# A change to a kernel

A Trainium2 kernel in raw Bass. Each change is traced through the code before it is run; then its result is given, and at the end why.

## The inputs

From the reference program:

~~~python
D_MODEL = 1024
BATCH = 1
SEQ = 512
DEPTH = 1
MIX_WIDTH = D_MODEL
CONV_WIDTH = MIX_WIDTH // 2
CONV_GROUPS = 8
CONV_K = 3
MLSTM_HEADS = 4
MLSTM_V_DIM = (MIX_WIDTH - CONV_WIDTH) // MLSTM_HEADS
MLSTM_QK_DIM = MLSTM_V_DIM // 2
CHUNK = 128
D_FF = 2816
FFN_RESIDUAL_SCALE = 0.5
EPS = 1e-6
NEG_INF = -1e30
IN_SIZES = (CONV_WIDTH, CONV_WIDTH, CONV_WIDTH,
            MLSTM_HEADS * MLSTM_QK_DIM, MLSTM_HEADS * MLSTM_QK_DIM,
            MLSTM_HEADS * MLSTM_V_DIM, MLSTM_HEADS * MLSTM_V_DIM,
            2 * MLSTM_HEADS, 2 * MLSTM_HEADS)
W_IN_COLS = sum(IN_SIZES)
N_HEADS = 16
HEAD_DIM = D_MODEL // N_HEADS
D_ATTN = N_HEADS * HEAD_DIM
BLOCK_Q = 128
SB_SCALE = HEAD_DIM ** -0.5
POOL_WINDOWS = (2, 4, 8, 16)
N_POOL_GROUPS = len(POOL_WINDOWS)
D_POOL = D_MODEL
POOL_GROUP_DIM = D_POOL // N_POOL_GROUPS
SPLITS = (D_ATTN, D_ATTN, D_ATTN, D_ATTN, D_POOL, D_POOL, D_MODEL, D_MODEL)
IN_COLS = sum(SPLITS)
_drawn_inputs = setup_inputs
def setup_inputs(seed=0):
    out = dict(first_inputs(seed))
    for name, value in second_inputs(seed + 1).items():
        if name != "x":
            out[name + "_2"] = value
    return out
def setup_inputs(seed=0):
    import zlib
    import numpy as np
    out = dict(_drawn_inputs(seed))
    spreads = {}
    factors = {'conv_b': 4.475,
     'gate_i_bias': 8.0,
     'mlstm_norm': 3.189,
     'norm_ffn2_post': 3.614,
     'norm_gain_2': 8.0,
     'b_ada_2': 8.0,
     'pool_scale_2': 8.0}
    for name, (base, spread) in spreads.items():
        noise = np.random.default_rng([zlib.crc32(name.encode()), seed]).standard_normal(out[name].shape)
        drawn = base * np.exp(spread * noise) if base else spread * noise
        out[name] = __import__('jax').numpy.asarray(drawn.astype(out[name].dtype))
    for name, factor in factors.items():
        out[name] = (out[name] * factor).astype(out[name].dtype)
    return out
~~~

## The kernel

This version passes the check below. Parts that the changes do not touch are left out, as marked.

~~~python
import concourse.bass as bass
from concourse import mybir
from contextlib import ExitStack
fp32 = mybir.dt.float32
f32r = mybir.dt.float32r
bf16 = mybir.dt.bfloat16
ALU = mybir.AluOpType
ACT = mybir.ActivationFunctionType
AX = mybir.AxisListType
P = 128
T = 512
TB = T // P
D = 1024
KD = D // P
FF = 2816
KF = FF // P
SLOT = 2048
CB = SLOT // KD
EPS = 1e-6
NEG = -1e30
ORDER = [7, 6, 4, 0, 1, 2, 3, 5]
HEADS = 4
DK = 64
DV = 128
CONV = 512
QO, KO, VO, OO, GO = 3 * CONV, 3 * CONV + 256, 3 * CONV + 512, 3 * CONV + 1024, 3 * CONV + 1536
PAIRS = 8
WINDOWS = (2, 4, 8, 16)
ZSCALE = 0.125
NFI = 2 * FF // CB
NFO = KF // 2
S_F1I = 0
S_F1O = S_F1I + NFI
S_MIX = S_F1O + NFO
S_MO = S_MIX + 12
S_F2I = S_MO + 4
S_F2O = S_F2I + NFI
S_ATT = S_F2O + NFO
S_POOL = S_ATT + 2 * PAIRS
S_FIN = S_POOL + 9
S_OUT = S_FIN + 16
S_END = S_OUT + 4
POOL_ORDER = [("u", 0), ("u", 1), ("z", 0), ("u", 2), ("z", 1), ("u", 3), ("z", 2), ("z", 3)]
# ... lines 44 to 58 stand in the diff
                    4: [("mm", 1, 0, 0), ("S", 1, 1, 0), ("div", 1, 0, 0)], 5: [("S", 1, 1, 1)], 6: [("mm", 1, 0, 1), ("S", 1, 1, 2), ("div", 1, 0, 1)],
                    7: [("S", 1, 1, 3), ("prep", 1, 1, 0)]}),
         (0, "bg", {0: [("prep", 1, 1, 1), ("weigh", 1, 1, 0)], 1: [("weigh", 1, 1, 1)], 3: [("mm", 1, 1, 0), ("div", 1, 1, 0)],
                    4: [("conv", 0)], 6: [("mm", 1, 1, 1), ("div", 1, 1, 1), ("hn", 1, 0)], 7: [("hn", 1, 1)]}),
         (1, "o", {2: [("hx", 1, 0), ("hx", 1, 1)], 6: [("hy", 1, 0)], 7: [("hy", 1, 1)]}),
         (1, "cg", {0: [("hz", 1, 0)], 1: [("hz", 1, 1)], 2: [("split", 0)], 4: [("split", 1)]}),
         (1, "hc", {}),
         (1, "bg", {0: [("conv", 1)]})]
WORK = {}
# ... lines 68 to 74 stand in the diff
ATT_PE = {0: [("Q", 0, 0), ("Q", 0, 1), ("PV", 1), ("V",)], 1: [("Q", 0, 2)], 2: [("Q", 0, 3)], 4: [("T", 0, 0), ("Q", 1, 0)],
          5: [("T", 0, 1)], 7: [("Q", 1, 1), ("T", 0, 2), ("Q", 1, 2)], 8: [("T", 0, 3)], 9: [("Q", 1, 3)],
          10: [("PV", 0), ("T", 1, 0)], 12: [("T", 1, 1)], 13: [("T", 1, 2)], 15: [("T", 1, 3)]}
ATT_ACT = {0: [("v2",), ("Q", 0, 0), ("sum", 1), ("Q", 0, 1), ("hi", 0, 0), ("V",)], 1: [("Q", 0, 2)], 2: [("Q", 0, 3), ("gah",)],
           4: [("T", 0, 0), ("hi", 0, 1), ("Q", 1, 0)], 5: [("T", 0, 1)], 7: [("T", 0, 2), ("sz",), ("Q", 1, 1)],
           8: [("T", 0, 3), ("Q", 1, 2)], 9: [("Q", 1, 3), ("k own",), ("hi", 1, 0)], 10: [("T", 1, 0), ("hi", 1, 1)],
           12: [("T", 1, 1), ("q own",), ("sum", 0)], 13: [("T", 1, 2), ("k other",)], 15: [("T", 1, 3)]}
ATT_DVE = {0: [("Q", 0, 0), ("sum", 1), ("gate",), ("Q", 0, 1), ("lo", 0, 0), ("V",)], 1: [("Q", 0, 2)],
           4: [("T", 0, 0), ("Q", 0, 3)], 5: [("T", 0, 1), ("lo", 0, 1), ("Q", 1, 0)], 7: [("T", 0, 2), ("zs",), ("Q", 1, 1)],
           8: [("T", 0, 3), ("Q", 1, 2)], 9: [("Q", 1, 3), ("gal",)], 10: [("T", 1, 0), ("lo", 1, 0)],
           12: [("T", 1, 1), ("k low",), ("sum", 0)], 13: [("T", 1, 2), ("q low",)], 15: [("T", 1, 3), ("lo", 1, 1)]}
ATT_LATE = ("PV", 1), ("sum", 1), ("gate",), ("gah",), ("gal",)
class Chain:
    def __init__(self, engine, sem):
        self.engine, self.sem, self.base, self.n, self.i, self.per = engine, sem, 0, 0, None, 0
    def enter(self, i, per, start=0):
        self.base, self.n, self.i, self.per = self.base + self.n - start * per, 0, i, per
    def leave(self, end):
        assert self.n == self.per, self.n
        self.base, self.n, self.i = self.base + end * self.per, 0, None
    def link(self, instruction):
        self.n += 1
        at = self.base + self.n
        if self.i is not None:
            at = self.i * self.per + at
        instruction.then_inc(self.sem, 1)
        self.engine.wait_ge(self.sem, at)
def program(nc, a, out):
    with ExitStack() as ctx:
        keep = ctx
        def sb(name, shape, dt=fp32, where=None):
            return (where or keep).enter_context(nc.sbuf_tensor(name, shape, dt))
        def sem(name):
            return ctx.enter_context(nc.semaphore(name))
# ... lines 109 to 120 left out
        ident = sb("ident", [P, P])
# ... lines 122 to 134 left out
        cT = sb("cT", [P, 2, TB, 64])
# ... lines 136 to 152 left out
        with ExitStack() as phase:
# ... lines 154 to 161 left out
            Mb = sb("Mb", [P, 4, T], where=phase)
            mrow = sb("mrow", [64, T], where=phase)
# ... lines 164 to 206 left out
                zb = sb("zb", [P, KD, T], where=inner)
                uS = sb("uS", [P, 2, T], where=inner)
                p1 = sb("p1", [P, 2, T], where=inner)
            mg = sb("mg", [P, KD, T], where=phase)
            sm = sb("sm", [P, 2, T], where=phase)
            sn = sb("sn", [P, 2, T], where=phase)
        sb2, m1, p2, m2, sz = tt, tt, sq, sq, h7
        pvl, v2 = acc, rstd
        ps = ctx.enter_context(nc.psum_tensor("ps", [P, 8, T], fp32))
        raw_full = [sem(f"raw_full{i}") for i in range(2)]
        hi_done, lo_done, hi_front = sem("hi_done"), sem("lo_done"), sem("hi_front")
        raw_first, hi_first, lo_first = sem("raw_first"), sem("hi_first"), sem("lo_first")
        slot_used = sem("slot_used")
        x_in, par_in = [sem(f"x_in{b}") for b in range(TB)], sem("par_in")
        gates_in = sem("gates_in")
        const_done, par_cols, par_ready = sem("const_done"), sem("par_cols"), sem("par_ready")
        xt_mm = sem("xt_mm")
        x_ready = sem("x_ready")
        x_act = sem("x_act")
        x_odd = sem("x_odd")
        sq_done, acc_step, sum_done = sem("sq_done"), sem("acc_step"), sem("sum_done")
        var_done, rstd_done, rb_done = sem("var_done"), sem("rstd_done"), sem("rb_done")
        bank_done = sem("bank_done")
        gt_done, ut_done = sem("gt_done"), sem("ut_done")
        t_done, ah_done, a_ready = sem("t_done"), sem("ah_done"), sem("a_ready")
        silu_done, hid_ready = sem("silu_done"), sem("hid_ready")
        rhi_done, rlo_done = sem("rhi_done"), sem("rlo_done")
        h7_done = sem("h7_done")
        sc_done, ada_in, ada_step, ada_mm, mod_done = sem("sc_done"), sem("ada_in"), sem("ada_step"), sem("ada_mm"), sem("mod_done")
        act_self, dve_self, pool_self = sem("act_self"), sem("dve_self"), sem("pool_self")
        gpad, gw_hi, gw_lo, gate_mm = sem("gpad"), sem("gw_hi"), sem("gw_lo"), sem("gate_mm")
        edges = sem("edges")
        z_done, abs_done, ln_done, rows_done, erow_done = sem("z_done"), sem("abs_done"), sem("ln_done"), sem("rows_done"), sem("erow_done")
# ... lines 240 to 245 stand in the diff
        att_init = sem("att_init")
        vp_done = sem("vp_done")
        pv_low, pv_sum = sem("pv_low"), sem("pv_sum")
        q_mm, sig_done, w_done, t_mm, thi_done, tlo_done = sem("q_mm"), sem("sig_done"), sem("w_done"), sem("t_mm"), sem("thi_done"), sem("tlo_done")
        v_mm, vhi_done, vlo_done, pv_mm, ga_done, gah_done, gal_done = sem("v_mm"), sem("vhi_done"), sem("vlo_done"), sem("pv_mm"), sem("ga_done"), sem("gah_done"), sem("gal_done")
        qe_done, ke_done, ve_done, sz_done, zs_done = sem("qe_done"), sem("ke_done"), sem("ve_done"), sem("sz_done"), sem("zs_done")
        u_in, zsig, zb_done, d_done, dhi_done, dlo_done = sem("u_in"), sem("zsig"), sem("zb_done"), sem("d_done"), sem("dhi_done"), sem("dlo_done")
        pw_mm, yb_t, ybh_done, ybl_done = sem("pw_mm"), sem("yb_t"), sem("ybh_done"), sem("ybl_done")
        sm_done, m_done, mg_done = sem("sm_done"), sem("m_done"), sem("mg_done")
        ot_mm, ota_done, otv_done, out_done = sem("ot_mm"), sem("ota_done"), sem("otv_done"), sem("out_done")
        vectors = [("norm_ffn1_pre", 8), ("norm_ffn1_post", 8), ("norm_mix_pre", 8), ("norm_mix_post", 8),
                   ("norm_ffn2_pre", 8), ("norm_ffn2_post", 8), ("norm_gain_2", 8), ("final_gain_2", 8),
                   ("c_2", 8), ("b_ada_2", 24), ("pool_scale_2", 8), ("conv_w", 12), ("conv_b", 4), ("mlstm_norm", 4)]
        col, n_par = {}, 0
        for name, rows in vectors:
            col[name] = n_par
            n_par += rows
        def pcol(name, k):
            return par[:, col[name] + k:col[name] + k + 1]
        def load_vectors(engine, names, loaded):
            for name, rows in names:
                at = col[name]
                engine.dma_start(par_rows[at:at + rows, :], flat(a[name]).rearrange("(r p) -> r p", p=P)).then_inc(loaded, 16)
        def flat(ap):
            n = len(ap.shape)
            letters = " ".join("abc"[:n])
            return ap if n == 1 else ap.rearrange(f"{letters} -> ({letters})")
        def wview(name):
            w = a[name]
            w = w.rearrange("o r c -> (o r) c") if len(w.shape) == 3 else w
            return w.rearrange("(k p) c -> p k c", p=P)
        W1I, W1O = wview("w_ffn1_in"), wview("w_ffn1_out")
        W2I, W2O = wview("w_ffn2_in"), wview("w_ffn2_out")
        WMI, WMO = wview("w_mix_in"), wview("w_mix_out")
        WHI, WHO = wview("w_in_2"), wview("w_out_2")
        WBA, WBB = wview("w_branch_a_2"), wview("w_branch_b_2")
        WAD = wview("w_ada_2")
        PWV = a["pool_w_2"].rearrange("o g (k p) c -> p (o g k) c", p=P)
        evacuated = {slot: (pf_done, n) for slot, n in MIX_READ.items()}
        R_F1, R_MO, R_F2, R_OUT = 0, NFO, NFO + 4, 2 * NFO + 4
        def whole(o, last, j):
            return (bank_done, 7 * o + j + 1) if j < 7 else (slot_used, last + 1)
        X_DVE = 5
        FIRST, OTHER = slice(SLOT // 2, SLOT), slice(0, SLOT // 2)
        XB = {0: 0, 1: X_DVE, 2: X_DVE + 8, 3: X_DVE + 16, 4: X_DVE + 20}
        ACC = {stage: 6 * stage - 3 * (stage > 6) for stage in range(8)}
        T_OF = {1: 0, 3: 1, 5: 2, 6: 3, 7: 4}
        OUT_ORDER = ORDER[1:] + ORDER[:1]
        OUT_ACT, OUT_DVE = [4, 1, 7], [2, 3, 5, 0, 6]
        def span(direction, b):
            return (b * P, T) if direction == 0 else (0, (b + 1) * P)
        def gc_at(i):
            return i * (i + 1) // 2 * P + i
        def wt_of(i):
            return Wt[:, i * (i + 1) // 2 * P:(i + 1) * (i + 2) // 2 * P]
# ... lines 301 to 306 stand in the diff
            for b in range(TB):
                sp.dma_start(xtok[:, b, :], a["x"][0, b * P:(b + 1) * P, :]).then_inc(x_in[b], 16)
            load_vectors(sp, vectors[9:], par_in)
            def load(n, source):
                w = raw[n % 2][:, :].rearrange("p (k c) -> p k c", k=source.shape[1])
                sp.dma_start(w, source).then_inc(raw_full[n % 2], 16)
            def load_two(n, left, right):
                w = raw[n % 2][:, :].rearrange("p (k c) -> p k c", k=KD)
                sp.dma_start(w[:, :, 0:P], left).then_inc(raw_full[n % 2], 16)
                sp.dma_start(w[:, :, P:2 * P], right).then_inc(raw_full[n % 2], 16)
            def ffn(base_in, w_in, base_out, w_out):
                if base_in:
                    sp.wait_ge(lo_done, base_in - 1)
                    load(base_in, w_in[:, :, 0:CB])
                else:
                    w = raw[0][:, :].rearrange("p (k c) -> p k c", k=KD)
                    sp.dma_start(w[:, KD // 2:KD, :], w_in[:, KD // 2:KD, 0:CB]).then_inc(raw_first, 16)
                    sp.dma_start(w[:, 0:KD // 2, :], w_in[:, 0:KD // 2, 0:CB]).then_inc(raw_full[0], 16)
                if base_in:
                    sp.wait_ge(lo_done, base_in)
                load(base_in + 1, w_in[:, :, FF:FF + CB])
                with sp.Fori(1, NFI // 2) as i:
                    gate, up = sp.snap(i * CB), sp.snap(i * CB + FF)
                    sp.wait_ge(lo_done, i * 2 + (base_in - 1))
                    load(base_in, w_in[:, :, bass.ds(gate, CB)])
                    sp.wait_ge(lo_done, i * 2 + base_in)
                    load(base_in + 1, w_in[:, :, bass.ds(up, CB)])
                with sp.Fori(0, NFO // 2) as i:
                    chunk = [sp.snap(i * 4), sp.snap(i * 4 + 2)]
                    for j in range(2):
                        sp.wait_ge(lo_done, i * 2 + (base_out + j - 1))
                        load(base_out + j, w_out[:, bass.ds(chunk[j], 2), :])
                sp.wait_ge(lo_done, base_out + NFO - 2)
                load(base_out + NFO - 1, w_out[:, 2 * (NFO - 1):2 * NFO, :])
            ffn(S_F1I, W1I, S_F1O, W1O)
            for j, (p, kind, _) in enumerate(MIXER):
# ... lines 343 to 346 left out
                else:
                    c0 = {"v": VO, "o": OO, "cg": CONV, "hc": 2 * CONV, "bg": 0}[kind] + CB * p
# ... lines 349 to 387 left out
        def _(pool):
# ... lines 389 to 391 left out
            nc.gpsimd.memset(ident[:], 0.0)
# ... lines 393 to 399 left out
            for m in (ident, identb):
# ... lines 401 to 414 left out
            def add_squares(stage):
                for j in range(1, 7):
                    pool.wait_ge(sq_done, 8 * stage + j + 1)
                    if j == 1 and stage:
                        pool.wait_ge(sum_done, stage)
                    if j > 1:
                        pool.wait_ge(acc_step, ACC[stage] + j - 1)
                    nc.gpsimd.tensor_tensor(acc[:], sq[:, 0, :] if j == 1 else acc[:], sq[:, j % 2, :], ALU.add).then_inc(acc_step, 1)
            def add_residual(stage, x_stage):
                for j, k in list(enumerate(ORDER))[1:]:
                    pool.wait_ge(t_done, 8 * T_OF[stage] + j + 1)
                    nc.gpsimd.tensor_tensor(xT[:, k, :], tt[:, j % 2, :], xT[:, k, :], ALU.add).then_inc(x_ready, 1)
            add_squares(0)
            pool.wait_ge(sc_done, 1)
            with pool.Fori(0, 3 * KD) as j:
                chain.enter(j, 3)
                pool.dma_start(ada_raw[:, :, :], WAD[:, :, bass.ds(j * P, P)]).then_inc(ada_in, 16)
                pool.wait_ge(ada_in, j * 16 + 16)
                chain.link(nc.gpsimd.tensor_tensor(ada_raw[:, :, :], ada_raw[:, :, :],
                                                   sc[:, :].unsqueeze(2).to_broadcast([P, KD, P]), ALU.mult))
                chain.link(nc.gpsimd.tensor_tensor(ada_raw[:, 0:4, :], ada_raw[:, 0:4, :], ada_raw[:, 4:8, :], ALU.add))
                chain.link(nc.gpsimd.tensor_tensor(ada_raw[:, 0:2, :], ada_raw[:, 0:2, :], ada_raw[:, 2:4, :], ALU.add))
                nc.gpsimd.tensor_tensor(ada[:, bass.ds(j * P, P)], ada_raw[:, 0, :], ada_raw[:, 1, :],
                                        ALU.add).then_inc(ada_step, 1)
                pool.wait_ge(ada_step, j + 1)
            chain.leave(3 * KD)
            pool.wait_ge(rlo_done, 2)
            nc.gpsimd.memset(gh[:].bitcast(fp32), 0.0)
            nc.gpsimd.memset(gl[:].bitcast(fp32), 0.0).then_inc(gpad, 1)
            add_residual(1, 1)
            pool.wait_ge(slot_used, S_MIX)
            nc.gpsimd.memset(ql[:].bitcast(fp32), 0.0)
            nc.gpsimd.memset(vS[:, :, :, P:P + 1], 1.0)
# ... lines 448 to 453 stand in the diff
            nc.gpsimd.memset(kl[:].bitcast(fp32), 0.0)
            for i in range(TB):
                last = nc.gpsimd.memset(Gc[:, gc_at(i + 1) - 1:gc_at(i + 1)], 1.0)
            last.then_inc(att_init, 1)
            for j in range(1, KD, 2):
                k = ORDER[j]
                pool.wait_ge(t_done, 8 * T_OF[5] + j + 1)
                nc.gpsimd.tensor_tensor(xT[:, k, :], tt[:, j % 2, :], xT[:, k, :], ALU.add).then_inc(x_odd, 1)
            add_squares(7)
        @block.scalar
        def _(act):
            chain = Chain(act, act_self)
            load_vectors(act, vectors[:9], par_in)
            def hi(n, i=0):
                step = landed[n] - landed[n - 2] if n >= 2 else 16
                act.wait_ge(raw_full[n % 2], i * step + landed[n])
                if n >= 2:
                    act.wait_ge(slot_used, i * 2 + (n - 1))
                nc.scalar.activation(wh[n % 2][:], raw[n % 2][:], ACT.Copy).then_inc(hi_done, 1)
            def squares(stage, ready, banks=False):
                for j, k in enumerate(ORDER):
                    ready(j, k)
                    if stage == 6:
                        target = sq6(j)
                    elif j >= 2:
                        act.wait_ge(acc_step, ACC[stage] + max(1, j - 2))
                    elif stage:
                        act.wait_ge(*((acc_step, ACC[stage]) if j == 0 else (sum_done, stage)))
                    if stage != 6:
                        target = sq[:, j % 2, :]
                    source = xT[:, k, :] if not banks else ps[:, k, :] if k < 7 else h7[:]
                    nc.scalar.activation(target, source, ACT.Square).then_inc(sq_done, 1)
            def root(stage):
# ... lines 487 to 549 left out
            def other_half():
                act.wait_ge(raw_full[0], landed[0])
                nc.scalar.activation(wh[0][:, OTHER], raw[0][:, OTHER], ACT.Copy).then_inc(hi_done, 1)
            scaled_hi(0, 0, "norm_ffn1_pre", between=other_half)
            hi(1)
            squares(0, lambda j, k: None)
            nc.scalar.activation(sc[:], par[:, col["c_2"]:col["c_2"] + KD], ACT.Silu).then_inc(sc_done, 1)
            act.wait_ge(const_done, 1)
            load_root(3)
            ffn(0, 0, S_F1I, S_F1O)
            act.wait_ge(gpad, 1)
            act.wait_ge(gates_in, 16 * 5)
            for q in range(4):
                last = nc.scalar.activation(gh[:, :, 32 * q:32 * q + HEADS], gw[:, :, HEADS * q:HEADS * q + HEADS], ACT.Copy)
            last.then_inc(gw_hi, 1)
            post_norm(1, 0, S_MIX - 1)
            scaled_hi(1, 1, "norm_mix_pre")
            squares(2, lambda j, k: None)
            hi(S_MIX + 1)
            def from_work(step, target, view=None):
                act.wait_ge(wk_mm, WORK[step])
                source = ps[:, 4 + WORK[step] % 2, :]
                nc.scalar.activation(target, source if view is None else view(source), ACT.Copy).then_inc(wk_free, 1)
            def mixer_step(kind, *step):
                if kind == "spread":
                    root(2)
                elif kind == "rows" and step[0] == 0:
                    act.wait_ge(zr_done, 1)
                    nc.scalar.activation(zrow, zrow, ACT.Identity, bias=gbias[:]).then_inc(z_done, 1)
                    act.wait_ge(abs_done, 1)
                    chain.link(nc.scalar.activation(lrow, lrow, ACT.Exp))
                    nc.scalar.activation(lrow, lrow, ACT.Ln, bias=1.0).then_inc(ln_done, 1)
                elif kind == "rows" and step[0] == 2:
                    act.wait_ge(rows_done, 1)
# ... lines 584 to 592 stand in the diff
                elif kind == "vt":
                    act.wait_ge(u_mm, 4 * step[0])
                    from_work((kind, *step), vS[:, step[1], :, 0:P], lambda s: s.rearrange("p (b d) -> p b d", d=P))
                elif kind == "prep":
                    p, h, d = step
                    u, row = 4 * p + 2 * h + d, 32 * d + 2 * p + h
# ... lines 599 to 604 stand in the diff
                        if t1 > t0:
                            nc.scalar.activation(E[:, u % 2, b, t0:t1], Mb[:, 2 * h + d, t0:t1], ACT.Exp, bias=bias, scale=-1.0)
                        last = nc.scalar.activation(E[:, u % 2, b, b * P:(b + 1) * P], dg[:, b, :], ACT.Exp, bias=bias)
                    last.then_inc(E_done, 1)
                elif kind == "hn":
                    head = 2 * step[0] + step[1]
                    act.wait_ge(hr_done, head + 1)
                    nc.scalar.activation(h4[:, head, :], h4[:, head, :], ACT.Sqrt).then_inc(hsr_done, 1)
                elif kind == "hy":
                    from_work((kind, *step), tt[:, step[1], :])
                elif kind == "split":
                    unit = MIX_OUT[step[0]]
                    act.wait_ge(u_mm, 8)
                    act.wait_ge(*(evacuated[0, "bg"] if step[0] == 0 else (y_done, 2)))
                    nc.scalar.activation(yh[:, step[0], :, :], y_unit[unit], ACT.Copy).then_inc(rhi_done, 1)
            for n, (p, what, during) in enumerate(MIXER):
                b = 2 * (n % 2)
                for k in range(KD):
                    if k == 3 and n and MIXER[n - 1][1] != "qk":
                        hi(S_MIX + n + 1)
                    for step in during.get(k, ()):
                        mixer_step(*step)
                if what == "qk":
                    hi(S_MIX + n + 2)
                    act.wait_ge(*evacuated[p, what])
                    for h in range(2):
                        last = nc.scalar.activation(k2m[HALF[h], h, :], kS[HALF[h], :], ACT.Copy)
                        nc.scalar.activation(q2m[HALF[h], h, :], qS[HALF[h], :], ACT.Copy)
                    last = nc.scalar.activation(q2m[HALF[1], 0, :], qS[HALF[0], :], ACT.Copy)
                    last = nc.scalar.activation(q2m[HALF[0], 1, :], qS[HALF[1], :], ACT.Copy)
                    last.then_inc(qk_hi, 1)
                elif what == "o":
                    act.wait_ge(*evacuated[p, what])
                    nc.scalar.activation(sgo[:, 2 * p:2 * p + 2, :], sgo[:, 2 * p:2 * p + 2, :], ACT.Sigmoid).then_inc(so_done, 1)
# ... lines 639 to 821 left out
        def _(dve):
# ... lines 823 to 895 left out
            def ffn(f, stage, base_in, base_out):
                r2 = rstd[:].unsqueeze(1).to_broadcast([P, 2, T])
# ... lines 898 to 931 left out
            for j, k in enumerate(ORDER[:X_DVE]):
                dve.wait_ge(xt_mm, j + 1)
                nc.vector.tensor_copy(xT[:, k, :], ps[:, k, :]).then_inc(x_ready, 1)
                if j == 1:
                    dve.wait_ge(xt_mm, KD + 1)
                    chain.link(nc.vector.tensor_copy(par[:, 0:n_par], ps[:, 7, 0:n_par]))
                    for name in ("norm_ffn1_post", "norm_ffn2_post"):
                        cols = par[:, col[name]:col[name] + KD]
                        last = nc.vector.tensor_scalar(cols, cols, 0.5, None, ALU.mult)
# ... lines 941 to 950 left out
            for q in range(4):
                cols = slice(32 * q, 32 * q + HEADS)
                last = nc.vector.tensor_tensor(gl[:, :, cols], gw[:, :, HEADS * q:HEADS * q + HEADS],
                                               gh[:, :, cols].bitcast(fp32), ALU.subtract)
            last.then_inc(gw_lo, 1)
            post_norm(1, 0, S_MIX - 1, "norm_ffn1_post", 1, after=lambda j: scaled_lo(j, 1, "norm_mix_pre"))
            lo(S_MIX + 1)
            def mixer_step(kind, *step):
                if kind == "ada" and step[0] == 7:
                    dve.wait_ge(ada_mm, 1)
                    chain.link(nc.vector.tensor_tensor(mod[:], ps[:, 7, 0:24], par[:, col["b_ada_2"]:col["b_ada_2"] + 24], ALU.add))
                    chain.link(nc.vector.tensor_scalar(gmod[:], mod[:, 8:16], 1.0, None, ALU.add))
                    nc.vector.tensor_tensor(gmod[:], gmod[:], par[:, col["norm_gain_2"]:col["norm_gain_2"] + 8], ALU.mult).then_inc(mod_done, 1)
                elif kind == "spread":
                    variance(2, 4)
                    chain.link(nc.vector.tensor_copy(rstd[:], ps[:, 4, :]))
                    chain.link(nc.vector.tensor_tensor(rsq, rstd[:], rstd[:], ALU.mult))
                elif kind == "rows" and step[0] == 0:
                    dve.wait_ge(gate_mm, 1)
                    nc.vector.tensor_tensor(zrow, ps[:, 6, :], rstd[:], ALU.mult).then_inc(zr_done, 1)
                    dve.wait_ge(z_done, 1)
                    nc.vector.scalar_tensor_tensor(lrow, zrow, -1.0, zrow, ALU.mult, ALU.min).then_inc(abs_done, 1)
                elif kind == "rows" and step[0] == 1:
                    dve.wait_ge(ln_done, 1)
                    chain.link(nc.vector.scalar_tensor_tensor(frow, zrow[64:128, :], 0.0, lrow[64:128, :], ALU.min, ALU.subtract))
                    f, r = slice(0, 32), slice(32, 64)
                    zeros = zero1[0:32, :].to_broadcast([32, T])
                    zeros_r = zero1[32:64, :].to_broadcast([32, T])
                    nc.vector.tensor_tensor_scan(brow[f, :], frow[f, :], zeros, 0.0, ALU.add, ALU.add)
                    chain.link(nc.vector.tensor_tensor_scan(brow[r, ::-1], frow[r, ::-1], zeros_r, 0.0, ALU.add, ALU.add))
                    chain.link(nc.vector.tensor_tensor(crow, zrow[0:64, :], brow, ALU.subtract))
                    nc.vector.tensor_tensor_scan(mrow[f, :], crow[f, :], crow[f, :], NEG, ALU.max, ALU.max)
                    chain.link(nc.vector.tensor_tensor_scan(mrow[r, ::-1], crow[r, ::-1], crow[r, ::-1], NEG, ALU.max, ALU.max))
                    chain.link(nc.vector.scalar_tensor_tensor(erow[:], brow, -1.0, mrow[:], ALU.mult, ALU.subtract))
                    nc.vector.tensor_scalar(erow[:], erow[:], 88.0, None, ALU.min).then_inc(rows_done, 1)
# ... lines 986 to 992 stand in the diff
                                                   mask[:].unsqueeze(1).to_broadcast([P, TB, P]), ALU.mult, ALU.add).then_inc(dg_done, 1)
                elif kind == "weigh":
                    p, h, d = step
                    u = 4 * p + 2 * h + d
                    dve.wait_ge(E_done, u + 1)
                    dve.wait_ge(wk_free, WORK["S", p, h, TB - 1])
                    for b in range(TB):
                        t0, t1 = span(d, b)
                        last = nc.vector.tensor_tensor(E[:, u % 2, b, t0:t1], E[:, u % 2, b, t0:t1], Sx[:, b, t0:t1], ALU.mult)
                    last.then_inc(p_ready, 1)
                elif kind == "div":
                    p, h, d = step
                    u, row = 4 * p + 2 * h + d, 32 * d + 2 * p + h
                    dve.wait_ge(u_mm, u + 1)
                    blocks = ps[:, 6:8, 0:2 * (DV + 1)].rearrange("p w (b d) -> p w b d", d=DV + 1)
                    den, numer = blocks[:, :, :, DV], blocks[:, :, :, 0:DV]
                    each = d4[:].unsqueeze(3).to_broadcast([P, 2, 2, DV])
                    chain.link(nc.vector.tensor_tensor(d4[:], den, cT[:, 1, :, row].rearrange("p (w b) -> p w b", w=2), ALU.max))
                    chain.link(nc.vector.scalar_tensor_tensor(d4[:], den, -1.0, d4[:], ALU.mult, ALU.max))
                    chain.link(nc.vector.reciprocal(d4[:], d4[:]))
                    target = hs[:, h, :].rearrange("p (w b d) -> p w b d", w=2, d=DV)
                    if d == 0:
                        nc.vector.tensor_tensor(target, numer, each, ALU.mult).then_inc(h_done, 1)
                    else:
                        chain.link(nc.vector.tensor_tensor(dt_[:].rearrange("p (w b d) -> p w b d", w=2, d=DV), numer, each, ALU.mult))
                        nc.vector.tensor_tensor(hs[:, h, :], hs[:, h, :], dt_[:], ALU.add).then_inc(h_done, 1)
                    dve.wait_ge(h_done, u + 1)
                elif kind == "hn":
                    p, h = step
                    mean = h4[:, 2 * p + h, :]
                    chain.link(nc.vector.tensor_tensor(dt_[:], hs[:, h, :], hs[:, h, :], ALU.mult))
                    chain.link(nc.vector.tensor_reduce(mean, dt_[:].rearrange("p (b d) -> p b d", d=DV), AX.X, ALU.add))
                    chain.link(nc.vector.tensor_scalar(mean, mean, 1.0 / DV, EPS, ALU.mult, ALU.add))
                    nc.vector.reciprocal(mean, mean).then_inc(hr_done, 1)
                elif kind == "hx":
# ... lines 1028 to 1031 left out
                    nc.vector.tensor_tensor(target, target, h4[:, head, :].unsqueeze(2).to_broadcast([P, TB, DV]), ALU.mult).then_inc(hn_done, 1)
                elif kind == "hz":
                    p, h = step
                    head = 2 * p + h
                    dve.wait_ge(wk_free, WORK["hy", p, h])
# ... lines 1037 to 1039 left out
                elif kind == "conv":
                    p = step[0]
                    dve.wait_ge(*evacuated[p, "hc"])
                    dve.wait_ge(wk_free, WORK["S", 1, 1, TB - 1])
# ... lines 1044 to 1051 left out
                    chain.link(nc.vector.tensor_tensor(ct[:], ct[:], rstd[:].unsqueeze(1).to_broadcast([P, 2, T]), ALU.mult))
# ... lines 1053 to 1057 left out
            for n, (p, what, during) in enumerate(MIXER):
# ... lines 1059 to 1065 left out
                sums, r2 = ps[:, b:b + 2, :], rstd[:].unsqueeze(1).to_broadcast([P, 2, T])
                if what == "qk":
                    if p:
                        dve.wait_ge(wk_free, WORK["S", 0, 1, TB - 1])
# ... lines 1070 to 1079 left out
                elif what == "v":
                    if p:
                        dve.wait_ge(wk_free, WORK["vt", 0, 1])
# ... lines 1083 to 1085 left out
                elif what == "cg":
                    if p:
                        dve.wait_ge(*evacuated[0, "hc"])
                    nc.vector.tensor_tensor(cgS[:], sums, rsq.unsqueeze(1).to_broadcast([P, 2, T]), ALU.mult).then_inc(pf_done, 1)
                elif what == "hc":
                    dve.wait_ge(*evacuated[p, "cg"])
# ... lines 1092 to 1111 left out
            def att_step(step, r):
                kind, h = step[0], step[1] if len(step) > 1 else 0
                if kind == "Q":
# ... lines 1115 to 1118 left out
                    chain.link(nc.vector.tensor_tensor_scan(Gc[:, at:at + n][:, ::-1], g1[:, idx % 2, 0:n][:, ::-1],
                                                            zero1[:].to_broadcast([P, n]), 1.0, ALU.mult, ALU.add))
# ... lines 1121 to 1202 left out
            def pooled(g):
# ... lines 1204 to 1212 left out
                chain.link(nc.vector.tensor_tensor(target[:, :, 0:w], source[:, :, 0:w],
                                                   invc[:, g, 0:w].unsqueeze(1).to_broadcast([P, 2, w]), ALU.mult))
# ... lines 1215 to 1307 left out
            for n in OUT_DVE:
                dve.wait_ge(ot_mm, n + 1)
                k = OUT_ORDER[n]
                nc.vector.tensor_tensor(outS[:, :, k * P:(k + 1) * P], ps[:, k, :].rearrange("p (b d) -> p b d", d=P),
                                        r4[:].unsqueeze(2).to_broadcast([P, TB, P]), ALU.mult).then_inc(otv_done, 1)
        @block.tensor
        def _(pe):
# ... lines 1315 to 1374 left out
            def spread(stage, bank):
                pe.wait_ge(rstd_done, stage + 1)
                for b in range(TB):
                    last = nc.tensor.transpose(ps[:, bank, b * P:(b + 1) * P], r4[:, b:b + 1].to_broadcast([P, P]), ident[:])
# ... lines 1379 to 1416 left out
            for b in range(TB):
                pe.wait_ge(x_in[b], 16)
                for k in ORDER:
                    last = nc.tensor.transpose(ps[:, k, b * P:(b + 1) * P], xtok[:, b, k * P:(k + 1) * P], ident[:])
                    if b == TB - 1:
                        last.then_inc(xt_mm, 1)
            pe.wait_ge(par_in, 16 * len(vectors))
            pe.wait_ge(x_ready, 1)
            nc.tensor.transpose(ps[:, 7, 0:n_par], par_rows[0:n_par, :], ident[0:n_par, 0:n_par]).then_inc(xt_mm, 1)
            ffn(0, 0, 0, S_F1I, S_F1O, 0)
            def use_work(*step):
                if WORK[step] > 2:
                    pe.wait_ge(wk_free, WORK[step] - 2)
                return ps[:, 4 + WORK[step] % 2, :]
            def mixer_step(kind, *step):
                if kind == "gates":
                    pe.wait_ge(gw_lo, 1)
                    pe.wait_ge(t_done, 8 * T_OF[1] + 2)
                    for j, k in enumerate(ORDER):
                        pe.wait_ge(a_ready, 8 * 1 + j + 1)
                        last = three(ps[:, 6, :], (gh[:, k, :], gl[:, k, :]), (ah[:, k, :], al[:, k, :]), j == 0, j == KD - 1)
                    last.then_inc(gate_mm, 1)
                elif kind == "ada":
                    pe.wait_ge(ada_step, 3 * KD)
                    for j in range(3 * step[0], 3 * step[0] + 3):
                        last = nc.tensor.matmul(ps[:, 7, j:j + 1], ada[:, j * P:(j + 1) * P], ones[:, 0:1], start=True, stop=True)
                    if step[0] == 7:
                        last.then_inc(ada_mm, 1)
                elif kind == "sums":
                    sums(2, 4)
                elif kind == "spread":
                    spread(2, 4)
                elif kind == "cols":
                    pe.wait_ge(erow_done, 1)
                    bank = use_work(kind)
                    for w, source in enumerate((crow, erow)):
                        for b in range(TB):
# ... lines 1454 to 1465 stand in the diff
                    pe.wait_ge(edges, 1)
                    bank, at = use_work(kind, *step), slice(b * P, (b + 1) * P)
                    nc.tensor.matmul(bank, k2m[:, h, at], q2m[:, h, :], start=True, stop=False)
                    nc.tensor.matmul(bank, k2m[:, h, at], ql[:, h, :], start=False, stop=True).then_inc(wk_mm, 1)
                elif kind == "vt":
                    p, h = step
                    pe.wait_ge(*evacuated[p, "v"])
                    bank = use_work(kind, *step)
                    for b in range(TB):
                        last = nc.tensor.transpose(bank[:, b * P:(b + 1) * P], vT[:, h, b * P:(b + 1) * P], ident[:])
                    last.then_inc(wk_mm, 1)
                elif kind == "mm":
                    p, h, d = step
                    u = 4 * p + 2 * h + d
                    pe.wait_ge(p_ready, u + 1)
                    pe.wait_ge(wk_free, WORK["vt", p, h])
                    pe.wait_ge(mod_done, 1)
                    pe.wait_ge(h_done, u)
                    pe.wait_ge(edges, 1)
                    for w in range(2):
                        seen = [(t, b) for t in (2 * w, 2 * w + 1) for b in (range(t + 1) if d == 0 else range(t, TB))]
                        for j, (t, b) in enumerate(seen):
                            at = (t - 2 * w) * (DV + 1)
                            last = nc.tensor.matmul(ps[:, 6 + w, at:at + DV + 1], E[:, u % 2, b, t * P:(t + 1) * P], vS[:, h, b, :],
                                                    start=j == 0, stop=j == len(seen) - 1)
                    last.then_inc(u_mm, 1)
                elif kind == "hy":
                    p, h = step
                    pe.wait_ge(hn_done, 2 * p + h + 1)
                    bank = use_work(kind, *step)
                    for b in range(TB):
                        last = nc.tensor.transpose(bank[:, b * P:(b + 1) * P], hs[:, h, b * P:(b + 1) * P], ident[:])
                    last.then_inc(wk_mm, 1)
# ... lines 1499 to 1505 left out
            def free(c):
                if c == 4:
                    pe.wait_ge(wk_free, len(WORK))
# ... lines 1509 to 1531 left out
            def att_step(step, r):
# ... lines 1533 to 1544 left out
                elif kind == "V":
                    pe.wait_ge(ve_done, r + 1)
                    pe.wait_ge(tlo_done, r * 8)
                    for b in range(TB):
                        last = nc.tensor.transpose(ps[:, 6, b * P:(b + 1) * P], v2[:, b * P:(b + 1) * P], ident[:])
                    last.then_inc(v_mm, 1)
                elif kind == "T":
# ... lines 1552 to 1558 left out
                    for b in range(i + 1):
                        last = nc.tensor.transpose(ps[:, 6, b * P:(b + 1) * P], wt_of(i)[:, b * P:(b + 1) * P], ident[:])
# ... lines 1561 to 1640 left out
            def turn(j):
                k = ORDER[j]
                pe.wait_ge(t_done, 8 * T_OF[7] + j + 1)
                for b in range(TB):
                    source = h7[:, b * P:(b + 1) * P] if k == 7 else tt[:, j % 2, b * P:(b + 1) * P]
                    last = nc.tensor.transpose(ps[:, k, b * P:(b + 1) * P], source, ident[:])
# ... lines 1647 to 1650 left out
def kernel(**inputs):
# ... lines 1652 to 1657 left out
    for name, value in inputs.items():
        value = np.ascontiguousarray(value)
        arrays["in_" + name] = value
        aps[name] = nc.dram_tensor("in_" + name, value.shape, m.dt.from_np(value.dtype), kind="ExternalInput").ap()
    out = nc.dram_tensor("out_0", (1, T, D), m.dt.float32, kind="ExternalOutput").ap()
    program(nc, aps, out)
    return run(nc, [arrays], core_ids=[0]).results[0]["out_0"]
~~~

## The check

Each version is built for the chip and then run in the instruction-level simulator with its race detector on. The run must end, and the outputs must be finite and agree with the reference within bounds. A version can fail by a data race, a semaphore race, a deadlock, NaN or inf, wrong values, a read of memory that it has not written, or a refusal by the build. The simulator fills memory that was never written with NaN and refuses most reads of bytes that still belong to an earlier tile.

## Change 1, to the kernel above

~~~diff
--- before.py
+++ after.py
@@ -44,15 +44,15 @@
 MIXER = [(0, "qk", {0: [("gates",), ("ada", 0)], 1: [("ada", 1)], 2: [("ada", 2)], 3: [("ada", 3)], 4: [("ada", 4), ("sums",)],
                     5: [("ada", 5)], 6: [("ada", 6), ("spread",)], 7: [("ada", 7), ("rows", 0)]}),
          (0, "v", {3: [("rows", 1)]}),
-         (0, "cg", {1: [("S", 0, 0, 0), ("S", 0, 0, 1)], 2: [("S", 0, 0, 2), ("S", 0, 0, 3), ("rows", 2)], 3: [("bc", 0, 0)],
-                    4: [("bc", 0, 1)], 5: [("cols",), ("bc", 0, 2)], 6: [("bc", 0, 3), ("prep", 0, 0, 0)],
+         (0, "cg", {1: [("S", 0, 0, 0), ("S", 0, 0, 1)], 2: [("S", 0, 0, 2), ("S", 0, 0, 3), ("rows", 2)],
+                    5: [("cols",)], 6: [("prep", 0, 0, 0)],
                     7: [("vt", 0, 0), ("vt", 0, 1), ("prep", 0, 0, 1), ("weigh", 0, 0, 0)]}),
          (0, "o", {0: [("weigh", 0, 0, 1)], 2: [("mm", 0, 0, 0), ("div", 0, 0, 0)], 3: [("S", 0, 1, 0)],
                    4: [("mm", 0, 0, 1), ("S", 0, 1, 1), ("div", 0, 0, 1)], 5: [("S", 0, 1, 2), ("prep", 0, 1, 0)], 6: [("S", 0, 1, 3)],
                    7: [("prep", 0, 1, 1), ("weigh", 0, 1, 0)]}),
          (1, "qk", {0: [("weigh", 0, 1, 1)], 2: [("mm", 0, 1, 0), ("div", 0, 1, 0)], 4: [("mm", 0, 1, 1), ("div", 0, 1, 1)],
-                    5: [("bc", 1, 0), ("hn", 0, 0)], 6: [("bc", 1, 1), ("hn", 0, 1)], 7: [("bc", 1, 2)]}),
-         (1, "v", {0: [("bc", 1, 3), ("hx", 0, 0), ("hx", 0, 1)], 5: [("S", 1, 0, 0), ("S", 1, 0, 1)],
+                    5: [("hn", 0, 0)], 6: [("hn", 0, 1)]}),
+         (1, "v", {0: [("hx", 0, 0), ("hx", 0, 1)], 5: [("S", 1, 0, 0), ("S", 1, 0, 1)],
                    6: [("S", 1, 0, 2), ("hy", 0, 0), ("prep", 1, 0, 0)],
                    7: [("S", 1, 0, 3), ("hy", 0, 1), ("prep", 1, 0, 1)]}),
          (0, "hc", {0: [("weigh", 1, 0, 0), ("weigh", 1, 0, 1)], 1: [("hz", 0, 0), ("hz", 0, 1)], 2: [("vt", 1, 0), ("vt", 1, 1)],
@@ -68,7 +68,7 @@
 for _, _, during in MIXER:
     for k in sorted(during):
         for step in during[k]:
-            if step[0] in ("S", "cols", "bc", "vt", "hy"):
+            if step[0] in ("S", "cols", "vt", "hy"):
                 WORK[step] = len(WORK) + 1
 MIX_OUT = (0, 2, 3, 1)
 MIX_READ = {entry[:2]: n + 1 for n, entry in enumerate(MIXER)}
@@ -240,6 +240,8 @@
         wk_mm, wk_free = sem("wk_mm"), sem("wk_free")
         pf_done, so_done = sem("pf_done"), sem("so_done")
         zr_done, qk_hi, qk_lo = sem("zr_done"), sem("qk_hi"), sem("qk_lo")
+        row_out = sem("row_out")
+        row_in = [sem(f"row_in{u}") for u in range(4)]
         dg_done, E_done, p_ready = sem("dg_done"), sem("E_done"), sem("p_ready")
         u_mm, h_done, hr_done, hsr_done, hn_done = sem("u_mm"), sem("h_done"), sem("hr_done"), sem("hsr_done"), sem("hn_done")
         y_done = sem("y_done")
@@ -301,6 +303,7 @@
         HALF = slice(0, DK), slice(DK, 2 * DK)
         def sq6(j):
             return hid[:, j, :]
+        spare = nc.dram_tensor("spare", (64, T), fp32, kind="Internal").ap()
         block = ctx.enter_context(nc.Block())
         @block.sync
         def _(sp):
@@ -448,6 +451,15 @@
             nc.gpsimd.memset(ux[:, :, 0:1], 0.0)
             nc.gpsimd.memset(ux[:, :, T + 1:T + 2], 0.0).then_inc(edges, 1)
             add_squares(2)
+            pool.wait_ge(rows_done, 1)
+            pool.dma_start(spare[:, :], mrow[:, :]).then_inc(row_out, 16)
+            pool.wait_ge(row_out, 16)
+            for p in range(2):
+                for u in range(4):
+                    if p:
+                        pool.wait_ge(E_done, u + 1)
+                    row = 32 * (u % 2) + 2 * p + u // 2
+                    pool.dma_start(Mb[:, u, :], spare[row:row + 1, :].partition_broadcast(P)).then_inc(row_in[u], 16)
             add_residual(3, 2)
             pool.wait_ge(slot_used, S_ATT)
             nc.gpsimd.memset(vph[:].bitcast(fp32), 0.0)
@@ -584,9 +596,6 @@
                     nc.scalar.activation(erow[:], erow[:], ACT.Exp).then_inc(erow_done, 1)
                 elif kind == "cols":
                     from_work(("cols",), cT[:], lambda s: s.rearrange("p (w b r) -> p w b r", b=TB, r=64))
-                elif kind == "bc":
-                    act.wait_ge(p_ready, 4 * step[0])
-                    from_work((kind, *step), Mb[:, step[1], :])
                 elif kind == "S":
                     act.wait_ge(p_ready, 4 * step[0] + 2 * step[1])
                     from_work((kind, *step), Sx[:, step[2], :])
@@ -599,6 +608,7 @@
                     if u >= 2:
                         act.wait_ge(u_mm, u - 1)
                     act.wait_ge(dg_done, u + 1)
+                    act.wait_ge(wk_free, WORK[("cols",)])
                     for b in range(TB):
                         bias = cT[:, 0, b, row:row + 1]
                         t0, t1 = ((b + 1) * P, T) if d == 0 else (0, b * P)
@@ -986,7 +996,7 @@
                 elif kind == "prep":
                     p, h, d = step
                     u = 4 * p + 2 * h + d
-                    dve.wait_ge(wk_free, WORK["bc", p, 2 * h + d])
+                    dve.wait_ge(row_in[2 * h + d], 16 * (p + 1))
                     dve.wait_ge(E_done, u)
                     mask = (maskF, maskB)[d]
                     nc.vector.scalar_tensor_tensor(dg, Mb[:, 2 * h + d, :].rearrange("p (b t) -> p b t", t=P), -1.0,
@@ -1454,12 +1464,6 @@
                             at = (w * TB + b) * 64
                             last = nc.tensor.transpose(bank[:, at:at + 64], source[:, b * P:(b + 1) * P], ident[0:64, 0:64])
                     last.then_inc(wk_mm, 1)
-                elif kind == "bc":
-                    p, u = step
-                    pe.wait_ge(rows_done, 1)
-                    row = 32 * (u % 2) + 2 * p + u // 2
-                    nc.tensor.matmul(use_work(kind, *step), ident[0:64, row:row + 1].to_broadcast([64, P]), mrow[:],
-                                     start=True, stop=True).then_inc(wk_mm, 1)
                 elif kind == "S":
                     p, h, b = step
                     pe.wait_ge(qk_lo, p + 1)
~~~

### Trace

1. Hunks in order.
   - MIXER: the eight `bc` steps go. `cols` stays at k=5 and `prep 0 0 0` at k=6 of (0,"cg").
   - WORK: `bc` leaves the tuple, so numbers change.
   - Semaphores: `row_out` and `row_in[0..3]` are added.
   - DRAM: `spare` (64, 512) fp32, Internal.
   - Pool: after `add_squares(2)`, one store of `mrow` and eight broadcast loads into `Mb`.
   - ACT: the `bc` branch goes; `prep` waits `wk_free` at WORK of cols.
   - DVE: `prep` waits `row_in[2h+d]` at 16(p+1) instead of `wk_free`.
   - PE: the `bc` matmul goes, with its `rows_done` wait.

2. WORK by hand. S 0,0,0..3 are 1..4, cols 5, vt 0,0 and 0,1 are 6 and 7, S 0,1,0..3 are 8..11. The total is 16 S + 1 cols + 4 vt + 4 hy = 25, against 33. PE produces in MIXER order and ACT consumes in the same order, so `wk_mm >= WORK[step]` and `wk_free >= WORK[step] - 2` still pair. Example: cols takes bank 5 and waits `wk_free` 3, the evacuation of S 0,0,2 (bank 5). vt 0,0 takes bank 4 and waits 4, the evacuation of S 0,0,3. Step 25 takes bank 5 and waits 23. `free` at c == 4 waits `len(WORK)`, now 25, which is the true number of evacuations. All symbolic waits (`WORK["S", p, h, TB - 1]`, `WORK["vt", ...]`, `WORK["hy", ...]`) follow the new numbers.

3. Is `mrow` complete when the store reads it? Rows 0:32 and 32:64 are written by the two max scans. The second is linked, then `erow` is computed and linked, and the final `tensor_scalar` on `erow` raises `rows_done`. The earlier scan precedes the linked one on the same FIFO engine. Pool waits `rows_done` 1, so all 64 rows are written. The store has matching shapes, 64 x 512 fp32 on both sides.

4. DRAM read after write. Two DMAs on one queue are not ordered in completion, as the Trainium skill's DMA page states. Here `pool.wait_ge(row_out, 16)` stands between the store and the first load, and only one DMA increments `row_out`, so 16 means that everything landed. Closed.

5. Which row goes where? For index u the row is `32 * (u % 2) + 2 * p + u // 2`. The old PE code used the same formula. For p=0: 0, 32, 1, 33; for p=1: 2, 34, 3, 35. With u = 2h+d this equals `32 * d + 2 * p + h`, the row used for `cT`. The values are plain fp32 copies, so the numbers do not get worse.

6. First use of `Mb`. DVE `prep 0,0,0` waits `row_in[0]` 16 and reads `Mb[:, 0, :]` into `dg`, then raises `dg_done` 1. ACT waits `dg_done` 1 before its exp reads the same slice, so it is ordered behind the load through DVE. The same holds for u=1, 2, 3.

7. Second load over the first. Pool waits `E_done` u+1 before overwriting `Mb[:, u, :]`. Prep units come in order 0,1,2,3 and each raises `E_done` once, on ACT's last exp. That exp follows ACT's reads of `Mb[:, u]` and, through `dg_done`, DVE's read. For u=3 Pool waits 4. For p=1 DVE waits `row_in[u]` 32.

8. Can the DVE wait at 16 be met by the wrong load? The second load on `row_in[0]` is issued after `E_done` 1, which needs `dg_done` 1, which needs DVE past the wait at 16. The two increments cannot be in flight together. One semaphore per u also keeps partial counts of the four loads apart. No semaphore race.

9. Does Pool now block something needed for `E_done` 4? What follows the loads in Pool is `add_residual(3, 2)`, which waits on `t_done` of the post-mixer norm. What units 0..3 need from Pool (among others `edges`, `vS` ones, `acc_step` for stage 2, `ada_step`, `gpad`) is issued before. `add_squares(2)` needs `sq_done` from ACT's `squares(2)`, which precedes the mixer. rows 0 needs `gate_mm` and the spread, neither of which needs a later Pool instruction. Reaching `E_done` 4 takes `u_mm` 2 and `p_ready`, from PE and DVE. No cycle.

10. Waits lost with `bc`. PE's `rows_done` wait: its other readers of row data are the `cols` transposes, which wait `erow_done`, itself after `rows_done` on ACT. ACT's `p_ready >= 4p`: S 1,0,b carries `p_ready >= 4` itself. DVE's `wk_free` in `prep`: it once implied evacuations up to S 0,0,3; `weigh` waits `WORK["S", p, h, TB - 1]` itself.

11. `cT`. ACT writes it in `cols` and reads it as bias in `prep`, a same-engine read after write that formerly rode on `bc` through DVE. The new `act.wait_ge(wk_free, WORK[("cols",)])` waits 5, raised by the cols copy. DVE's `div` reads `cT[:, 1]` after `u_mm`, which follows `p_ready`, `E_done` and therefore ACT's wait. Closed.

12. Earlier contents of `Mb`'s bytes. The first writer is now a DMA just after `rows_done`, earlier than ACT's copies. `rows_done` follows `gate_mm` (PE past FFN1) and `ln_done` (ACT past FFN1), so earlier-phase users are behind it. `crow`, however, stays live until the cols transposes, and the loads do not wait for them. Would `crow` lie in `Mb`? Old copies into `Mb[:, 0]` and `Mb[:, 1]` preceded cols, which excludes those two slices; for slices 2 and 3 the definition is left out. No printed line puts it there.

13. Later reuse. The store's read of `mrow` is waited by Pool; the loads are waited by DVE at 32 for every u, and `dg_done` passes this to ACT. The next phase is behind all of them.

14. Legality. SWDGE loads without cast; a repeated DRAM source row with step 0 is allowed, and each destination element is named once. SBUF partitions come from dim 0. `spare[row:row + 1, :].partition_broadcast(P)` carries a size-1 dim; whether the builder folds it against [P, 512] is not printed. Five more semaphores leave the printed list under the 256 on the core, of which some are reserved. SBUF does not grow.

15. Weighing. No fault follows from a printed line. The riskiest new access is the p=1 load over `Mb[:, u, :]`, closed by `pool.wait_ge(E_done, u + 1)`. What remains is the broadcast shape at build and the unseen place of `crow`. The forecast is a pass.

Verdict before the run: it passes the check (chance of passing: 84 in 100).

### Result

The version passed the check.

## Why change 1 passed

A near version failed with a data race:

~~~text
RaceCondition: Single-core race (core 0)
READ(cT) without proper synchronization with prior op WRITE(cT) which is Activation instruction #138, but this READ is only synchronized with Activation instructions through #137.
Prior Instruction I-812 : ACT Activation wait:S[wk_mm]>=5 out=[dt.float32@cT_set:[[512, 128], [1, 512]]] in=[dt.float32@ps_set+2560:[[4096, 128], [1, 512]], 0, 1, 0] func=ActivationFunctionType.Copy  update:S[wk_free]++1
Current Instruction I-814 : ACT Activation wait:S[dg_done]>=1 out=[dt.float32@E_set+128:[[4096, 128], [1, 384]]] in=[dt.float32@Mb_set+128:[[2048, 128], [1, 384]], dt.float32@cT_set:[[512, 128], [1, 1]], -1, 0] func=ActivationFunctionType.Exp 
~~~

From that version to this one:

~~~diff
--- before.py
+++ after.py
@@ -609,4 +609,5 @@
                         act.wait_ge(u_mm, u - 1)
                     act.wait_ge(dg_done, u + 1)
+                    act.wait_ge(wk_free, WORK[("cols",)])
                     for b in range(TB):
                         bias = cT[:, 0, b, row:row + 1]
~~~

The easiest place to break is `cT`. ACT's `cols` copy writes it, and ACT's first `prep` reads it as the bias of an `Exp`.

In the kernel before the change, `("bc", 0, 3)` stood between them as work step 9. PE's `use_work` for it waited `wk_free` 7, the `cols` evacuation, and ACT then waited `wk_mm` 9 before `prep 0 0 0`. Removing `bc` removes that path. The other wait in `prep`, `dg_done`, now follows `row_in[0]` and `rows_done`, and neither implies that `cols` finished.

The near version shows this. I-812 is the `cols` copy (wait `wk_mm` >= 5, output `cT`). I-814 reads `cT` behind only `dg_done` >= 1, and the detector finds it synchronized through #137, not #138.

The only differing line, `act.wait_ge(wk_free, WORK[("cols",)])`, waits for 5. ACT's first four increments come from S 0,0,0 to S 0,0,3, so the fifth is the `cols` copy itself.

The deciding rule, that issue order on one engine does not make a read after write safe, comes from the message. The Trainium skill's VectorE page agrees: it reports a ScalarE accumulator output read stale as the next op's `scale`. A stale `cT` bias on a chip is not run.

The new DMA chain also holds, by `pool.wait_ge(row_out, 16)`, `pool.wait_ge(E_done, u + 1)` and one semaphore per `u`.

The trace in hindsight. The forecast was right. Step 11 decided it, by finding the `cT` read and the wait at 5 that closes it. One phrase there is false: "formerly rode on `bc` through DVE". DVE's first `prep` waited `wk_free` 5, while `cols` was step 7; the order ran through PE, whose `("bc", 0, 3)`, step 9, waited 7. The counts in step 2 (25 against 33, `cols` at 5) recount correctly. Step 12 left the place of `crow` open on left-out lines, and step 14 left the broadcast shape open; the pass settles both for the build and the simulator.

To carry over. When a change removes a round trip through another engine, check each same-engine read after write that spanned it. Recount which semaphore value ordered the pair, and find the wait or explicit drain that now covers the writer.
